# A change to a kernel

A Trainium2 kernel in raw Bass. Each change is traced through the code before it is run; then its result is given, and at the end why.

## The inputs

From the reference program:

~~~python
D_MODEL = 1024
BATCH = 1
SEQ = 2048
DEPTH = 1
DEC_BATCH = 8
DEC_SEQ = 1
PAST_LEN = 4096
PAGE_SIZE = 128
N_META = 16
D_MIX = D_MODEL
D_ATT = D_MIX // 2
D_RNN = D_MIX - D_ATT
HEAD_DIM = 64
N_ATT_HEADS = D_ATT // HEAD_DIM
N_RNN_BLOCKS = 8
RNN_BLOCK = D_RNN // N_RNN_BLOCKS
RNN_CONV = 4
RG_C = 8.0
D_FF = 11 * D_MODEL // 4
FFN_CONV = 3
Q_BLOCK = 128
EPS = 1e-6
ATT_SCALE = HEAD_DIM ** -0.5
FORGET_BIAS_LO = 2.0
FORGET_BIAS_HI = 6.0
D_IN = 3 * D_ATT + N_ATT_HEADS + 2 * D_RNN
SPLIT_IDX = (D_ATT, 2 * D_ATT, 3 * D_ATT, 3 * D_ATT + N_ATT_HEADS, 3 * D_ATT + N_ATT_HEADS + D_RNN)
kernel_name = 'fox_rglru_hymba_decode_step'
~~~

The reference program's inputs, by name, type and shape:

~~~text
x_prompt: float32 [1, 2048, 1024]
x_sample: float32 [8, 1, 1024]
cache_k: float32 [1, 320, 128, 8, 64]
cache_v: float32 [1, 320, 128, 8, 64]
cache_logf: float32 [1, 320, 128, 8]
state_rnn_h: float32 [1, 8, 512]
state_rnn_conv: float32 [1, 8, 3, 512]
state_ffn_conv: float32 [1, 8, 2, 2816]
page_table: int32 [8, 32]
meta_tokens: float32 [16, 1024]
norm_mix: float32 [1, 1024]
w_in: float32 [1, 1024, 2568]
b_forget: float32 [1, 8]
rnn_conv_w: float32 [1, 4, 512]
rnn_conv_b: float32 [1, 512]
w_rg_a: float32 [1, 8, 64, 64]
b_rg_a: float32 [1, 512]
w_rg_x: float32 [1, 8, 64, 64]
b_rg_x: float32 [1, 512]
rg_lambda: float32 [1, 512]
norm_att_out: float32 [1, 512]
norm_rnn_out: float32 [1, 512]
w_out: float32 [1, 1024, 1024]
norm_ffn: float32 [1, 1024]
w_ffn_up: float32 [1, 1024, 5632]
ffn_conv_w: float32 [1, 3, 2816]
ffn_conv_b: float32 [1, 2816]
w_ffn_down: float32 [1, 2816, 1024]
norm_final: float32 [1024]
~~~

## The kernel

This version passes the check below. Parts that the changes do not touch are left out, as marked.

~~~python
from contextlib import ExitStack
import numpy as np
import concourse.bass as bass
from concourse import mybir
F32 = mybir.dt.float32
F32R = mybir.dt.float32r
BF16 = mybir.dt.bfloat16
I32 = mybir.dt.int32
ALU = mybir.AluOpType
ACT = mybir.ActivationFunctionType
AX = mybir.AxisListType
P = 128
DM = 1024
KC = DM // P
DATT = 512
DRNN = 512
NH = 8
# ... lines 18 to 24 left out
NMETA = 16
# ... lines 26 to 29 left out
SEQ = 2048
TPR = NMETA + SEQ
NS = 8
TP = 2080
NB = 5
BW = TP // NB
NT = 17
TAIL = TP - (NT - 1) * P
# ... lines 38 to 161 left out
def build(nc, a, out):
    ctx = ExitStack()
    with ctx:
# ... lines 165 to 222 left out
        FD = sb("FD", [P, NT, 2 * NH], F32, m1f)
# ... lines 224 to 263 left out
        earlier = Vpg[:, 0].rearrange("p b n -> p (b n)")
# ... lines 265 to 304 left out
        gfin = sb("gfin", [P, DM], F32, m4)
        yr = sb("yr", [P, 4], F32, m4)
        yq = sb("yq", [P, 4, KC], F32, m4)
# ... lines 308 to 313 left out
        YT = sb("YT", [P, 4, DM], F32, m4)
# ... lines 315 to 323 left out
        PS = ctx.enter_context(nc.psum_tensor("PS", [P, 8, 512], F32))
# ... lines 325 to 366 left out
        go = sem("go")
# ... lines 368 to 448 left out
        y_tp = sem("y_tp")
        y_tk = sem("y_tk")
        y_sq = sem("y_sq")
        y_rc = sem("y_rc")
        y_nm = sem("y_nm")
        y_st = sem("y_st")
        block = ctx.enter_context(nc.Block())
        @block.sync
        def _(e):
# ... lines 458 to 460 left out
            e.dma_start(xin[0:NMETA, 0], a["meta_tokens"]).then_inc(x_first, 16)
            e.dma_start(xin[NMETA:P, 0], a["x_prompt"][0][0:P - NMETA, :]).then_inc(x_ld[0], 16)
            for t in range(1, NXI):
                e.dma_start(xin[:, t], a["x_prompt"][0][t * P - NMETA:(t + 1) * P - NMETA, :]).then_inc(x_ld[t], 16)
# ... lines 465 to 472 left out
            e.dma_start(xin[0:NMETA, 0], a["x_prompt"][0][SEQ - NMETA:SEQ, :]).then_inc(x_ld[0], 16)
            e.dma_start(xin[NMETA:NMETA + NS, 0], a["x_sample"][:, 0, :]).then_inc(x_last, 16)
# ... lines 475 to 488 left out
            def fetch_values(h, v):
                e.dma_start(VA[:, v, 0:16, 0:HD], vrows[0:SEQ, bass.ds(h * HD, HD)].rearrange("(t p) d -> p t d", p=P))\
                    .then_inc(va_ld[v], 16)
                e.dma_start(VA[0:NMETA, v, 16, 0:HD], vrows[SEQ:TPR, bass.ds(h * HD, HD)]).then_inc(va_ld[v], 16)
# ... lines 493 to 509 left out
            def fetch_keys(s, g):
                e.wait_ge(kpp, 16 * s + g - 3)
                e.sem_inc(go, 1)
                fetch_pages("cache_k", Kpg, kg_ld, s, g)
            def fetch_cached_values(s, g):
                e.wait_ge(vd, 16 * s + g + 1)
                e.sem_inc(go, 1)
                fetch_pages("cache_v", Vpg, vg_ld, s, g)
            def sync_head(i, u, order, more):
                for what, n in order:
# ... lines 520 to 523 left out
                    if what == "values" and more:
                        e.wait_ge(pv, 51 * i + 1)
                        e.sem_inc(go, 1)
                        fetch_values(i + 1, 1 - u)
                    if what == "head" and more > 1:
                        e.wait_ge(prep, 7 * i + 14)
                        e.sem_inc(go, 1)
                        e.wait_ge(dec, i + 3)
                        e.sem_inc(go, 1)
                        fetch_head(i + 2)
                    if what == "query" and more > 1:
                        e.wait_ge(kf, 4 * i + 5)
                        e.sem_inc(go, 1)
# ... lines 537 to 595 left out
            def fetch_v(m, u):
                src = a["w_out"][m] if m < 8 else a["w_up"][(m - 8) // 2, m % 2]
                e.dma_start(VR[:, u], src).then_inc(v_ld[u], 16)
            def fetch_norm(n):
                src = mixT.rearrange("(k p) n -> p k n", p=P)
                if n == 9:
                    e.dma_start(MF[:, 0:4, 9 * HB:TPR], src[:, 0:4, 9 * HB:TPR]).then_inc(mix_ld[n], 16)
                    e.dma_start(MF[:, 4:8, 9 * HB:TP], src[:, 4:8, 9 * HB:TP]).then_inc(mix_ld[n], 16)
                else:
                    e.dma_start(MF[:, :, cols(n, HB)], src[:, :, cols(n, HB)]).then_inc(mix_ld[n], 16)
            def fetch_x2_rows(n, half):
                b, s = n - 10, n % NRS
                src = x2T.rearrange("(k p) n -> p k n", p=P)
# ... lines 609 to 614 left out
                e.dma_start(NR[:, s, 4 * half:4 * half + 4], src[:, 4 * half:4 * half + 4, cols(b, HB)])\
# ... lines 616 to 665 left out
            def fetch_down(n, oc, h):
                if not (isinstance(n, int) and n < 2):
                    e.wait_ge(d_lo, n - 1)
                e.dma_start(DR[:, h], a["w_down"][oc, h]).then_inc(dr_ld[h], 16)
# ... lines 670 to 678 left out
            def fetch_x2(n, oc, j, v):
                if not (isinstance(n, int) and n < 2):
                    e.wait_ge(y_tp, n)
                e.dma_start(YX[:, v], x2T[bass.ds(oc * P, P), cols(j)]).then_inc(yx_ld[v], 16)
# ... lines 683 to 691 left out
            for j in range(NB):
                def sync_pair(i, last=False, fills=((), (), (), ())):
                    n, oc = 16 * j + 4 * i, 2 * i
                    ahead = not (last and j == NB - 1)
                    for c in range(4):
                        if c < 2:
                            fetch_down(n + c + 2, oc + 1, c)
                        elif ahead:
                            fetch_down(n + c + 2, 0 if last else oc + 2, c - 2)
                        if c == 1:
                            fetch_x2(8 * j + oc + 1, oc + 1, j, 1)
                        if c == 3 and ahead:
                            fetch_x2(8 * j + oc + 2, 0 if last else oc + 2, j + 1 if last else j, 0)
# ... lines 705 to 707 left out
                if j == 0:
# ... lines 709 to 715 left out
                    fetch_x2(1, 1, 0, 1)
                    e.dma_start(gfin[:], a["norm_final"][0].partition_broadcast(P)).then_inc(nf_ld, 16)
                    fetch_down(4, 2, 0)
                    fetch_down(5, 2, 1)
                    fetch_x2(2, 2, 0, 0)
                    sync_pair(1)
                else:
                    with e.Fori(0, 2) as i:
# ... lines 724 to 729 stand in the diff
            pool.inc(e.memset(identF[:], 0.0))
            pool.inc(e.memset(epsT[:], EPS))
            pool.settle()
            pool.inc(e.affine_select(out=identF[:], in_=identF[:], compare_op=ALU.not_equal, fill=1.0, base=0,
                                     pattern=[[-1, P]], channel_multiplier=1))
            for m in (identB, maskQ, maskK, onesF, triu, rh0, attS):
                pool.inc(e.memset(m[:], 1.0 if m in (onesF, triu) else 0.0))
            pool.settle()
# ... lines 738 to 745 left out
            def split_w(n, use, u):
# ... lines 747 to 749 left out
                e.sem_inc(go, 1)
# ... lines 751 to 757 left out
            for q in range(4):
                d = slice(q * PAGES, (q + 1) * PAGES)
                pool.inc(e.tensor_tensor(prior[d, d], triu[d, d], identF[d, d], ALU.subtract))
            e.wait_ge(x_tp, NT - NXI)
            e.memset(xin[0:TAIL, 0], 0.0).then_inc(x_pad, 1)
# ... lines 763 to 785 left out
            def prepare(i, v, first=0, last=7):
                own = 7 * i
                K = K0 if i == 0 else Kst2[:]
                if first == 0:
                    e.wait_ge(st_ld, 80 * i + 64)
                for n in range(first, last):
                    e.wait_ge(prep, own + n)
                    e.sem_inc(go, 1)
# ... lines 794 to 808 left out
            def pool_products(s, v, first, last):
                for g in range(first, last):
# ... lines 811 to 817 left out
                    e.sem_inc(go, 1)
                    e.tensor_tensor(prod[:, g % 4], Kpg[:, g % 4], qb[:, v].unsqueeze(1).to_broadcast([P, 2, DATT]),
# ... lines 820 to 876 left out
            e.wait_ge(kpp, 16 * NS)
# ... lines 878 to 880 left out
            def gain_v(m, u):
# ... lines 882 to 884 left out
                e.sem_inc(go, 1)
                gain = gains[:, 0:KC] if isinstance(m, int) and m < 8 else gains[:, KC:2 * KC]
                e.tensor_tensor(VR[:, u], VR[:, u], gain.unsqueeze(2).to_broadcast([P, KC, P]), ALU.mult)                    .then_inc(v_gn, 1)
            def halve_v(m, u):
# ... lines 889 to 893 left out
                e.sem_inc(go, 1)
# ... lines 895 to 909 left out
            def square(k, j, s, first):
# ... lines 911 to 913 left out
                else:
# ... lines 915 to 917 left out
                    e.tensor_tensor(R2[:, cols(j)], R2[:, cols(j)], sqt[:], ALU.add).then_inc(x2_acc, 1)
# ... lines 919 to 964 left out
        def _(e):
# ... lines 966 to 968 left out
            ):
                e.dma_start(dst, src).then_inc(c_ld, 16)
            act0 = Steps(e, a0)
            def mean_square(t, rows=P):
# ... lines 973 to 978 left out
                e.activation(st0[0:rows, s, 1:2], st0[0:rows, s, 0:1], ACT.Sqrt, bias=epsT[0:rows],
                             scale=1.0 / DM).then_inc(x_sq, 1)
            def empty(t, rows=P):
# ... lines 982 to 986 left out
                e.activation(XH[:, :, t * P:t * P + rows], nrm[:, :, 0:rows], ACT.Copy).then_inc(x_ev, 1)
                e.activation(xst[:, u, :, 0:rows], raw[:, :, 0:rows], ACT.Copy).then_inc(x_ev, 1)
# ... lines 989 to 1002 left out
            e.dma_start(rh0[:, :, 0:NS], a["rnn_h"]).then_inc(c_ld, 16)
# ... lines 1004 to 1006 left out
            def take_tail(ev, slot, stored):
                e.wait_ge(t_pe, ev + 2)
                e.wait_ge(t_st[slot], stored + 1)
                e.activation(TS[0:TAIL, slot, 0], PS[0:TAIL, 5, 0:P], ACT.Copy).then_inc(t_ev, 1)
                e.wait_ge(t_ev, ev + 2)
            lp = out["logf_prompt"][0, 0]
            def store_pair(c, forget=False):
                for j in range(NB):
                    store_block(2 * c + 1, j, xrT[bass.ds(c * P, P), :], z_st)
                    if forget and j == 0:
                        e.wait_ge(l_ax, 1)
                        e.activation(FE[:], FE[:], ACT.Exp, scale=-1.0).then_inc(l_ex, 1)
                    if forget and j == 2:
                        e.wait_ge(f_dv, 2)
                        e.dma_start(lp[0:SEQ, :].rearrange("(t p) h -> p t h", p=P), FL[:, 0:16]).then_inc(f_st, 16)
                        e.dma_start(lp[SEQ:TPR, :], FL[0:NMETA, 16]).then_inc(f_st, 16)
                        e.dma_start(out["logf_sample"][0, :, 0, :], FL[NMETA:NMETA + NS, 16]).then_inc(f_st, 16)
                take_tail(c, 0, 32 * c)
                e.dma_start(out["rnn_conv_prompt"][0, 0][:, bass.ds(c * P, P)],
                            TS[NMETA - 3:NMETA, 0, 0]).then_inc(t_st[0], 16)
                e.dma_start(out["rnn_conv_sample"][0][:, 2, bass.ds(c * P, P)],
                            TS[NMETA:NMETA + NS, 0, 0]).then_inc(t_st[0], 16)
                if forget:
# ... lines 1030 to 1032 left out
                    e.activation(sp[:, :, 2], sp[:, :, 1], ACT.Exp, scale=-1.0).then_inc(l_ex, 1)
# ... lines 1034 to 1044 left out
            def take_rows(ev, slot, stored, j, kv, c):
# ... lines 1046 to 1048 left out
                e.activation(TS[0:TAIL, slot, 3], PS[0:TAIL, 5, 3 * P:4 * P], ACT.Copy).then_inc(t_ev, 1)
# ... lines 1050 to 1056 left out
                if j == NB - 1:
                    e.dma_start(one_k[kv][:, f], TS[NMETA:NMETA + NS, slot, 3]).then_inc(t_st[slot], 16)
            def take_states(ev, slot, stored, c):
                e.wait_ge(t_pe, ev + 2)
                e.wait_ge(t_st[slot], stored + 1)
                e.activation(TS[0:TP - TPR + 1, slot, 0], PS[0:TP - TPR + 1, 5, 0:P], ACT.Copy).then_inc(t_ev, 1)
# ... lines 1063 to 1065 left out
                e.dma_start(out["rnn_h_sample"][0][:, f], TS[1:1 + NS, slot, 0]).then_inc(t_st[slot], 16)
            for i in range(2):
# ... lines 1068 to 1073 left out
                for u in range(2):
# ... lines 1075 to 1091 left out
                    e.dma_start(qrow[:, bass.ds(c * P, P)], TS[NMETA:NMETA + NS, slot, 0]).then_inc(t_st[slot], 16)
                    for j in range(NB):
# ... lines 1094 to 1097 left out
                        e.sem_inc(go, 1)
# ... lines 1099 to 1105 left out
                        e.sem_inc(go, 1)
                        e.activation(RW[:, cols(j)], RT[:, 1], ACT.Tanh, bias=sp[:, bass.ds(c, 1), 0],
                                     scale=sp[:, bass.ds(c, 1), 0]).then_inc(r_act, 1)
                        e.activation(RA[:, cols(j)], RT[:, 1], ACT.Exp, bias=sp[:, bass.ds(c, 1), 6],
                                     scale=sp[:, bass.ds(c, 1), 6]).then_inc(r_act, 1)
# ... lines 1111 to 1114 left out
                    e.activation(RW[:], RW[:], ACT.Sqrt, scale=0.25).then_inc(r_act, 1)
# ... lines 1116 to 1126 left out
            e.activation(KA[0:HD, 0], K0[0:HD], ACT.Copy).then_inc(prep, 1)
# ... lines 1128 to 1137 left out
            for g in range(2):
                for b in range(2):
                    e.wait_ge(lf_tp, 8 * g + b + 1)
                    e.activation(xtp[:, 512 * b:512 * b + 512], PS[:, b, :], ACT.Copy).then_inc(lf_ev, 1)
                for b in range(2):
                    e.wait_ge(lf_tp, 8 * g + b + 3)
                    e.activation(earlier[:, 512 * b:512 * b + 512], PS[:, 4 + b, :], ACT.Copy).then_inc(lf_ev, 1)
                for b in range(2):
                    e.wait_ge(lf_tp, 8 * g + b + 5)
                    e.activation(earlT[:, 512 * b:512 * b + 512], PS[:, 6 + b, :], ACT.Copy).then_inc(lf_ev, 1)
                for b in range(2):
                    e.wait_ge(lf_tp, 8 * g + b + 7)
                    e.activation(cwith[:, 4 * b:4 * b + 4, 4 * g:4 * g + 4],
                                 PS[:, 4 + b, :].rearrange("p (h s g) -> p h s g", h=4, g=PAGES), ACT.Copy).then_inc(lf_ev, 1)
            def sample_exp(s, v):
                e.wait_ge(kf, 4 * s + 5)
                e.sem_inc(go, 1)
# ... lines 1155 to 1194 left out
            def act_head(i, u, plan):
                for t, (j, kt, q0, n, kr) in enumerate(TILES):
# ... lines 1197 to 1199 left out
                    e.activation(PT[0:kr, t % 3, 0:n], PS[0:kr, (u + t) % 2, 0:n], ACT.Exp, scale=0.125).then_inc(ex, 1)
                    for what, n in plan[t - 1] if t else ():
# ... lines 1202 to 1208 left out
                        if what == "evict last":
# ... lines 1210 to 1228 left out
            e.wait_ge(de, NS)
# ... lines 1230 to 1236 left out
            def norm_root(n):
# ... lines 1238 to 1240 left out
                e.activation(NG[:, n % 2], PS[:, 5, 0:QW], ACT.Sqrt, bias=epsT[:], scale=2 / DM).then_inc(nrs, 1)
            def norm_high(n):
                c = cols(n, HB)
                e.wait_ge(nst, n + 1)
                e.activation(MH[:, :, c], MF[:, :, c], ACT.Copy).then_inc(nhi, 1)
            def x2_root(j):
                e.wait_ge(nmm, 10 + j + 1)
                e.activation(R2[:, cols(j)], PS[:, 5 + j % 2, 0:BW], ACT.Sqrt, bias=epsT[:], scale=1 / DM)\
                    .then_inc(nrs, 1)
            def x2_high(n):
                e.wait_ge(nr_ld[n % NRS], rows_landed(n))
                e.wait_ge(u_mm, 35 + (n - 10) // 2 + 1)
                e.activation(MH[:, :, cols(n - 10, HB)], NR[:, n % NRS], ACT.Copy).then_inc(nhi, 1)
# ... lines 1254 to 1285 left out
            def act_up(i, u):
# ... lines 1287 to 1290 left out
                for j in range(NB):
# ... lines 1292 to 1294 left out
                    if j == 1:
                        e.wait_ge(tt_pe, f + 2)
                        e.wait_ge(tt_st[u], 32 * i + 1)
                        e.activation(TT[:, u], PS[0:TAIL, 7, 0:P], ACT.Copy).then_inc(tt_ev, 1)
                        e.wait_ge(tt_ev, f + 2)
                        e.dma_start(out["ffn_conv_prompt"][0, 0][:, bass.ds(f * P, P)], TT[NMETA - 2:NMETA, u])\
                            .then_inc(tt_st[u], 16)
                        e.dma_start(out["ffn_conv_sample"][0][:, 1, bass.ds(f * P, P)], TT[NMETA:NMETA + NS, u])\
# ... lines 1303 to 1311 left out
            rows_of = [(m * P, w) for m, w in ((0, P), (1, P), (2, P), (3, TAIL))]
            def split_down(n, h):
# ... lines 1314 to 1316 left out
                e.activation(DH[h][:], DR[:, h], ACT.Copy).then_inc(d_hi, 1)
            def inner_high(j, q):
                f = FH * j + q
                e.wait_ge(gr_ld[f % NGR], inner_landed(f))
                if f >= RING:
                    e.wait_ge(dk, 176 * (j - 1) + (FH * 14 + 2 * (q - 5) + 2 if q >= 5 else 0))
                e.activation(GH[:, f % RING], GR[f % NGR], ACT.Copy).then_inc(gg_hi, 1)
            def take_sum(n, oc, v):
# ... lines 1325 to 1332 stand in the diff
                for m in range(3):
                    e.activation(ysq[:, m], src[:, m], ACT.Square, accum_out=yq[:, m, one])
                e.activation(ysq[0:TAIL, 3], src[0:TAIL, 3], ACT.Square, accum_out=yq[0:TAIL, 3, one]).then_inc(y_tk, 1)
            def final_root(j):
                e.wait_ge(y_rc, 3 * j + 1)
                e.activation(yr[:, 0:3], yr[:, 0:3], ACT.Sqrt, bias=epsT[:], scale=1.0 / DM)
                e.activation(yr[0:TAIL, 3:4], yr[0:TAIL, 3:4], ACT.Sqrt, bias=epsT[0:TAIL], scale=1.0 / DM)\
                    .then_inc(y_sq, 1)
            def final_store(j):
                yp = out["y_prompt"][0]
                for m, (o, w) in enumerate(rows_of):
                    e.wait_ge(y_nm, 4 * j + m + 2)
                    t = j * BW + o - NMETA
                    lo = max(0, -t)
                    hi = min(w, SEQ - t)
                    e.dma_start(yp[t + lo:t + hi, :], YT[lo:hi, m]).then_inc(y_st, 16)
                    if hi < w:
                        e.dma_start(out["y_sample"][:, 0, :], YT[hi:hi + NS, m]).then_inc(y_st, 16)
# ... lines 1351 to 1358 left out
            for j in range(NB):
                def act_pair(i, first=False, last=False, fills=((), (), (), ())):
                    n, oc = 16 * j + 4 * i, 8 * j + 2 * i
                    for c in range(4):
                        if not (j == NB - 1 and last and c == 3) and not (j == 0 and first and c < 2):
                            split_down(n + c + 1, (c + 1) % 2)
                        if c == 1 and not (first and j == 0):
                            take_sum(oc - 1, 7 if first else 2 * i - 1, 1)
                            if first:
                                final_root(j - 1)
# ... lines 1369 to 1375 stand in the diff
                            for q in fills[c]:
                                inner_high(j + 1, q)
                act_pair(0, first=True)
                act_pair(1)
                act_pair(2, fills=FILLS[0])
# ... lines 1381 to 1387 stand in the diff
            for s in tt_st:
                e.wait_ge(s, 16 * FC + 1)
            e.wait_ge(f_st, 96)
        @block.vector
        def _(e):
            e.wait_ge(c_ld, 16 * 5)
            def normalise(t, rows=P):
                s = t % NXI
# ... lines 1396 to 1398 left out
                e.reciprocal(st0[0:rows, s, 2:3], st0[0:rows, s, 1:2]).then_inc(d0, 1)
# ... lines 1400 to 1402 left out
            def low(t, rows=P):
# ... lines 1404 to 1406 left out
                c = slice(t * P, t * P + rows)
# ... lines 1408 to 1411 left out
            for t in range(NT):
                if t + 2 < NT:
                    normalise(t + 2, P if t + 2 < NT - 1 else TAIL)
                low(t, P if t < NT - 1 else TAIL)
            g_steps = Steps(e, dv)
            def half_log1p(z, t, p):
                g_steps.inc(e.tensor_scalar(t, z, 2.0, None, ALU.add))
                g_steps.settle()
                g_steps.inc(e.reciprocal(t, t))
# ... lines 1421 to 1426 left out
                for k in (15, 13, 11, 9, 7, 5, 3):
                    g_steps.settle()
                    g_steps.inc(e.scalar_tensor_tensor(out=p, in0=p, scalar=1.0 / k, in1=t, op0=ALU.add, op1=ALU.mult))
                g_steps.settle()
                g_steps.inc(e.scalar_tensor_tensor(out=p, in0=p, scalar=1.0, in1=z, op0=ALU.add, op1=ALU.mult))
# ... lines 1432 to 1438 left out
            hi, lo = FD[:, :, 0:NH], FD[:, :, NH:2 * NH]
            def log_forget():
# ... lines 1441 to 1443 left out
                e.scalar_tensor_tensor(out=FE[:], in0=FW[:], scalar=-2.0, in1=logit, op0=ALU.mult, op1=ALU.add)\
# ... lines 1445 to 1449 left out
                e.scalar_tensor_tensor(out=FL[:], in0=FL[:], scalar=-2.0, in1=FW[:], op0=ALU.mult, op1=ALU.add)\
                    .then_inc(f_dv, 1)
            def decay_sums():
# ... lines 1453 to 1456 left out
                for h in range(NH):
                    g_steps.inc(e.tensor_tensor_scan(FE[:, 1:NT, h], onesF[:, 0:NT - 1], FT[:, 0:NT - 1, h], 0.0,
                                                     ALU.mult, ALU.add))
                g_steps.settle()
                g_steps.inc(e.tensor_tensor(FE[:], FE[:], within, ALU.add))
                g_steps.settle()
                g_steps.inc(e.tensor_scalar(hi.bitcast(F32R), FE[:], -8.0, None, ALU.mult))
                g_steps.settle()
                e.scalar_tensor_tensor(out=lo.bitcast(F32R), in0=FE[:], scalar=-8.0, in1=hi, op0=ALU.mult,
# ... lines 1466 to 1487 left out
            g_steps.inc(e.tensor_reduce(fsel[:], identF[:].rearrange("p (c n) -> p n c", c=4)[:, 0:NH], AX.X, ALU.add))
# ... lines 1489 to 1492 left out
            for j in range(NB):
                e.wait_ge(g_mm, j + 1)
                e.tensor_scalar(RX[:, 3 + j * BW:3 + (j + 1) * BW], PS[:, FORGET_BANKS[j], 0:BW], bf[:, 0:1], None, ALU.add)\
# ... lines 1496 to 1506 left out
            g_steps.inc(e.scalar_tensor_tensor(out=sp[:, :, 0], in0=sp[:, :, 4], scalar=4.0, in1=sp[:, :, 5],
                                               op0=ALU.mult, op1=ALU.add))
# ... lines 1509 to 1516 left out
            for i in range(2):
                for u in range(2):
# ... lines 1519 to 1525 left out
                    smp = slice(TPR, TPR + NS)
                    for j in range(NB):
# ... lines 1528 to 1533 left out
                        if j == 0:
                            e.wait_ge(r_ld, 16 * c + 16)
                            e.wait_ge(r_act, 22 * c + 1)
                            g_steps.inc(e.tensor_scalar(r[:], x[:, 0:TP], tap(0), tap(4), ALU.mult, ALU.add))
                            g_steps.settle()
                        elif j < 4:
                            g_steps.inc(e.scalar_tensor_tensor(out=r[:], in0=x[:, j:j + TP], scalar=tap(j), in1=r[:],
                                                               op0=ALU.mult, op1=ALU.add))
                            g_steps.settle()
                        else:
# ... lines 1544 to 1551 left out
                            e.scalar_tensor_tensor(out=r[:, smp], in0=x[:, 3 + TPR:3 + TPR + NS], scalar=tap(3),
                                                   in1=r[:, smp], op0=ALU.mult, op1=ALU.add).then_inc(r_conv, 1)
# ... lines 1554 to 1559 left out
                    for j in range(NB):
# ... lines 1561 to 1566 left out
                        e.scalar_tensor_tensor(out=x[:, 3 + j * BW:3 + (j + 1) * BW], in0=RT[:, 0], scalar=1.0,
                                               in1=r[:, cols(j)], op0=ALU.add, op1=ALU.mult).then_inc(r_u, 1)
# ... lines 1569 to 1603 left out
            def piece_max(i, p, banks):
                qt, pc, k0, n, rows, _ = PIECES[p]
                e.wait_ge(mm_mx, 45 * i + p + 1)
                e.tensor_reduce(MP[0:rows, qt, pc:pc + 1], PS[0:rows, banks[p % len(banks)], 0:n], AX.X, ALU.max).then_inc(mx, 1)
                if p == len(PIECES) - 1:
                    e.wait_ge(mx, 45 * i + 45)
                    e.tensor_reduce(MX[:], MP[:], AX.X, ALU.max).then_inc(nm, 1)
                    e.wait_ge(nm, 2 * i + 1)
                    e.tensor_scalar(NM[:, :, HD].bitcast(F32R), MX[:], -1.0, None, ALU.mult).then_inc(nm, 1)
            def page_scores(s, v, g):
                e.wait_ge(kpp, 16 * s + g + 1)
                e.tensor_reduce(sc[:, v, 1 + 2 * g:3 + 2 * g, :], prod[:, g % 4].rearrange("p b (h d) -> p b h d", d=HD), AX.X,
                                ALU.add).then_inc(kd, 1)
            def new_bias(g):
# ... lines 1618 to 1621 left out
                e.tensor_tensor(cb[0:1, own, 0, :], cnew[0:1, own], PS[0:1, 6, 0:4 * NH].rearrange("p (h s) -> p s h", s=4),
                                ALU.add).then_inc(cb_ok, 1)
# ... lines 1624 to 1636 left out
            def scores_end(s, v):
# ... lines 1638 to 1644 left out
                e.tensor_reduce(scw[0:1, v, 0, :], knb[:, v].rearrange("p (h d) -> p h d", d=HD), AX.X, ALU.add).then_inc(kf, 1)
# ... lines 1646 to 1649 left out
                e.tensor_reduce(mloc[:, v], sc[:, v].rearrange("p g h -> p h g"), AX.X, ALU.max).then_inc(kf, 1)
            def sample_top(s, bank):
                e.wait_ge(mr, 2 * s + 2)
                e.tensor_reduce(mtop[:], PS[0:NH, bank, 0:P], AX.X, ALU.max).then_inc(kq, 1)
# ... lines 1654 to 1660 left out
            def sample_sums(s, v):
                e.wait_ge(de, s + 1)
                e.tensor_reduce(dsum[:, v], sc[:, v].rearrange("p g h -> p h g"), AX.X, ALU.add).then_inc(dn, 1)
                e.wait_ge(dn, 2 * s + 1)
                e.tensor_copy(dwide[:, v].rearrange("p (a h) -> p a h", h=NH),
                              dsum[:, v].unsqueeze(1).to_broadcast([P, P // NH, NH])).then_inc(dn, 1)
            def dve_head(i, u, plan):
                def invert(i, rows, w):
                    e.wait_ge(rd_ld, 48 * i + 16)
                    e.reciprocal(RD[0:rows, 1, 0:w], RD[0:rows, 0, 0:w]).then_inc(rd, 1)
# ... lines 1671 to 1706 left out
            def sample_invert(s):
                e.wait_ge(df, s + 2)
                e.reciprocal(dinv[:], PS[:, 7, 0:1]).then_inc(od_s, 1)
            def sample_divide(s):
# ... lines 1711 to 1714 left out
                e.sem_inc(go, 1)
                e.scalar_tensor_tensor(out=od[:], in0=PS[:, 7, :], scalar=dinv[:, 0:1], in1=headmask[:],
                                       op0=ALU.mult, op1=ALU.mult).then_inc(od_s, 1)
            def sample_keep(s):
                e.wait_ge(av, s + 1)
                e.tensor_copy(attS[:, :, bass.ds(s, 1)], PS[:, 7, 0:4].unsqueeze(2)).then_inc(at_s, 1)
# ... lines 1721 to 1725 left out
            at = slice((NB - 1) * BW, TPR)
            e.wait_ge(pv, 51 * NH + 1)
            e.reciprocal(AO[HD:HD + 1, 0, 0:LASTP], PS[HD:HD + 1, 4 + NB % 2, 0:LASTP]).then_inc(rd, 1)
# ... lines 1729 to 1733 left out
            e.wait_ge(at_s, NS + 1)
            e.wait_ge(on, 5 * NH + 5)
            e.wait_ge(kf, 4 * NS + 1)
            e.wait_ge(dn, 2 * NS)
# ... lines 1738 to 1741 left out
            def norm_invert(n):
                e.wait_ge(nrs, n + 1)
                e.reciprocal(NG[:, n % 2], NG[:, n % 2]).then_inc(nrc, 1)
            def norm_apply(n):
# ... lines 1746 to 1748 left out
                e.tensor_tensor(x, x, gain.unsqueeze(2).to_broadcast([P, 2, KC // 2, HB]), ALU.mult).then_inc(nst, 1)
# ... lines 1750 to 1754 left out
            def add_first_residual(k):
# ... lines 1756 to 1758 left out
                e.tensor_tensor(XS[:, s], XS[:, s], PS[:, s, 0:BW], ALU.add).then_inc(u_ev, 1)
            def add_residual(m, j):
                e.wait_ge(u_mm, 5 * m + j + 1)
                e.wait_ge(xs_ld[j], 16 * m + 16)
                e.tensor_tensor(XS[:, j], XS[:, j], PS[:, j, 0:BW], ALU.add).then_inc(u_ev, 1)
# ... lines 1764 to 1767 left out
            def x2_invert(j):
                e.wait_ge(nrs, 10 + j + 1)
                e.reciprocal(R2[:, cols(j)], R2[:, cols(j)]).then_inc(nrc, 1)
# ... lines 1771 to 1801 left out
            with e.Fori(0, FC // 2) as i:
                g_steps.start(i, 2 * (2 * NB + 3 + NB))
                for u in range(2):
# ... lines 1805 to 1810 left out
                    def convolve(j):
# ... lines 1812 to 1817 left out
                        g_steps.inc(e.tensor_scalar(d, x[:, o:o + BW], tap(0), tap(3), ALU.mult, ALU.add))
                        g_steps.settle()
                        g_steps.inc(e.scalar_tensor_tensor(out=d, in0=x[:, o + 1:o + 1 + BW], scalar=tap(1), in1=d,
                                                           op0=ALU.mult, op1=ALU.add))
                        g_steps.settle()
                        ins = e.scalar_tensor_tensor(out=d, in0=x[:, o + 2:o + 2 + BW], scalar=tap(2), in1=d,
                                                     op0=ALU.mult, op1=ALU.add)
                        if j == NB - 1:
                            g_steps.inc(ins)
                            d = d[:, LASTP:LASTP + NS]
                            g_steps.settle()
                            g_steps.inc(e.tensor_scalar(d, state(0), tap(0), tap(3), ALU.mult, ALU.add))
                            g_steps.settle()
                            g_steps.inc(e.scalar_tensor_tensor(out=d, in0=state(1), scalar=tap(1), in1=d,
                                                               op0=ALU.mult, op1=ALU.add))
                            g_steps.settle()
                            ins = e.scalar_tensor_tensor(out=d, in0=x[:, 2 + TPR:2 + TPR + NS], scalar=tap(2), in1=d,
                                                         op0=ALU.mult, op1=ALU.add)
# ... lines 1836 to 1860 left out
            e.wait_ge(gcv, 5 * FC + 1)
            rows_of = [(m * P, w) for m, w in ((0, P), (1, P), (2, P), (3, TAIL))]
            def inner_low(j, q):
                f = FH * j + q
                e.wait_ge(gg_hi, f + 1)
                e.tensor_tensor(GL[:, f % RING], GR[f % NGR], GH[:, f % RING].bitcast(F32), ALU.subtract)\
                    .then_inc(gg_lo, 1)
            def add_x2(n, v):
# ... lines 1869 to 1874 stand in the diff
                e.wait_ge(y_sq, j + 1)
                e.reciprocal(yr[:, 0:3], yr[:, 0:3]).then_inc(y_rc, 1)
                e.reciprocal(yr[0:TAIL, 3:4], yr[0:TAIL, 3:4]).then_inc(y_rc, 1)
                e.wait_ge(y_rc, 3 * j + 3)
                e.wait_ge(nf_ld, 16)
                for m, (o, w) in enumerate(rows_of):
                    e.scalar_tensor_tensor(out=YT[0:w, m], in0=YT[0:w, m], scalar=yr[0:w, m:m + 1], in1=gfin[0:w],
                                           op0=ALU.mult, op1=ALU.mult).then_inc(y_nm, 1)
            e.memset(yq[:], 0.0).then_inc(y_nm, 1)
            for q in range(FH):
                inner_low(0, q)
            for j in range(NB):
                def dve_pair(i, first=False, fills=((), (), (), ())):
                    oc = 8 * j + 2 * i
                    for c in range(4):
                        if j < NB - 1:
# ... lines 1891 to 1906 stand in the diff
            def turn(t, rows=P):
                u = t % 2
                e.wait_ge(x_hn, t + 1)
                if t >= 2:
                    e.wait_ge(x_ev, 2 * t - 2)
                    e.wait_ge(x_lo, t - 1)
                for src, b in ((hn[0:rows, t % NHN], 4 * u + 2), (xin[0:rows, t % NXI], 4 * u)):
                    for k in range(KC):
                        mm = e.transpose(PS[:, b + k // 4, (k % 4) * P:(k % 4) * P + rows],
                                         src[:, k * P:(k + 1) * P], identF[0:rows, 0:rows])
                mm.then_inc(x_tp, 1)
            for t in range(NT):
                turn(t, P if t < NT - 1 else TAIL)
            def project(n, u, j, hi, lo, w_hi_t, w_lo_t):
                e.wait_ge(g_ev, 5 * n + j + 1)
                for k in range(KC):
                    for q, (w, x) in enumerate(((w_hi_t, hi), (w_hi_t, lo), (w_lo_t, hi))):
# ... lines 1924 to 1968 left out
            def tail(j, c):
                if j == 0:
# ... lines 1971 to 1974 left out
                    e.transpose(PS[0:TAIL, 5, 0:P], ZS[:, NB - 1, 3 * P:BW], identF[:]).then_inc(t_pe, 1)
# ... lines 1976 to 1983 left out
            for i in range(2):
                for u in range(2):
# ... lines 1986 to 1994 left out
                    def after_k(j):
                        if j == 0:
                            e.wait_ge(g_ev, 5 * n + 10)
                            e.wait_ge(t_ev, ev + 1)
                            e.transpose(PS[0:TAIL, 5, 0:P], ZS[:, NB - 1, 3 * P:BW], identF[:]).then_inc(t_pe, 1)
# ... lines 2000 to 2017 left out
                    e.sem_inc(go, 1)
# ... lines 2019 to 2040 left out
            def maxima_rows(i, g):
# ... lines 2042 to 2045 left out
                e.sem_inc(go, 1)
# ... lines 2047 to 2091 left out
            def turn_max(s, v, bank):
# ... lines 2093 to 2095 left out
                e.sem_inc(go, 1)
                e.transpose(PS[0:NH, bank, 0:P], mloc[:, v], identF[:]).then_inc(mr, 1)
            def spread_max(s, bank):
                e.wait_ge(kq, 2 * s + 2)
                e.sem_inc(go, 1)
                e.matmul(PS[:, bank, P:P + NH], onesF[0:NH, :], mdiag[:], start=True, stop=True).then_inc(mr, 1)
            def pe_head(i, u, plan):
# ... lines 2103 to 2127 left out
                def weight_sum():
                    e.wait_ge(dn, 2 * i + 2)
                    e.wait_ge(at_s, i + 1)
                    e.sem_inc(go, 1)
                    e.matmul(PS[:, 7, 0:1], dwide[:, u], onesF[:, 0:1], start=True, stop=True).then_inc(df, 1)
                def pages(g):
# ... lines 2134 to 2140 left out
                    if ends:
                        e.wait_ge(va_ld[u], 24 * (i - u) + 48)
                        e.sem_inc(go, 1)
# ... lines 2144 to 2187 left out
            e.wait_ge(df, NS + 1)
            e.wait_ge(av, NS)
# ... lines 2190 to 2260 left out
            def values_chunk(f, u):
                e.wait_ge(v_lo, 2 * f + 10)
                for j in range(NB):
                    dense(9 + 2 * f, 1, j)
                    if j == 0:
                        e.wait_ge(u_ev, 5 * (8 + 2 * f) + 10)
                        e.wait_ge(tt_ev, f + 1)
                        e.sem_inc(go, 1)
                        e.transpose(PS[0:TAIL, 7, 0:P], GP[u][:, 2 + TP - TAIL:2 + TP], identF[:]).then_inc(tt_pe, 1)
# ... lines 2270 to 2272 left out
                    f = 2 * i + u + 1
                    e.wait_ge(v_lo, 2 * f + 9)
                    for j in range(NB):
                        dense(8 + 2 * f, 0, j)
                    values_chunk(f, 1 - u)
            e.wait_ge(v_lo, 51)
            for j in range(NB):
# ... lines 2280 to 2289 stand in the diff
                mm.then_inc(y_tp, 1)
            for j in range(NB):
                def pe_pair(i, first=False):
                    n, oc = 16 * j + 4 * i, 8 * j + 2 * i
                    for c in range(4):
                        v, h = c // 2, c % 2
                        e.wait_ge(d_lo, n + c + 1)
                        if h == 0 and not (first and j == 0):
                            e.wait_ge(y_ev, oc + v - 1)
                        for k in range(FH):
                            kk = FH * h + k
                            if first and v == 0 and kk % 2 == 0:
                                e.wait_ge(gg_lo, FH * j + kk // 2 + 1)
                            r, m = (FH * j + kk // 2) % RING, kk % 2
                            e.matmul(PS[:, v, 0:full(j)], DH[h][:, k], GH[:, r, m, 0:full(j)], start=(kk == 0), stop=False)
                            e.matmul(PS[:, v, 0:full(j)], DH[h][:, k], GL[:, r, m, 0:full(j)], start=False, stop=False)
# ... lines 2306 to 2318 stand in the diff
    ("rnn_h_prompt", (1, 1, DRNN)), ("rnn_conv_prompt", (1, 1, 3, DRNN)), ("ffn_conv_prompt", (1, 1, 2, DFF)),
    ("k_sample", (1, NS, 1, NH, HD)), ("v_sample", (1, NS, 1, NH, HD)), ("logf_sample", (1, NS, 1, NH)),
    ("rnn_h_sample", (1, NS, DRNN)), ("rnn_conv_sample", (1, NS, 3, DRNN)), ("ffn_conv_sample", (1, NS, 2, DFF)),
]
def chunked(w):
    rows, columns = w.shape
    return w.reshape(rows // P, P, columns // P, P).transpose(2, 1, 0, 3)
def lay_out(x):
# ... lines 2327 to 2346 left out
    o["rnn_state"] = x["state_rnn_conv"][0].reshape(NS, 3, 4, P).transpose(3, 2, 1, 0)
    o["rnn_h"] = x["state_rnn_h"][0].reshape(NS, 4, P).transpose(2, 1, 0)
    rows = [x["ffn_conv_w"][0][j] for j in range(3)] + [x["ffn_conv_b"][0]]
    o["ffn_table"] = np.stack(rows).reshape(4, FC, P).transpose(2, 1, 0)
    o["ffn_state"] = x["state_ffn_conv"][0].reshape(NS, 2, FC, P).transpose(3, 2, 1, 0)
# ... lines 2352 to 2371 left out
~~~

## The check

Each version is built for the chip and then run in the instruction-level simulator with its race detector on. The run must end, and the outputs must be finite and agree with the reference within bounds. A version can fail by a data race, a semaphore race, a deadlock, NaN or inf, wrong values, a read of memory that it has not written, or a refusal by the build. The simulator fills memory that was never written with NaN and refuses most reads of bytes that still belong to an earlier tile.

## Change 1, to the kernel above

~~~diff
--- before.py
+++ after.py
@@ -724,6 +724,10 @@
                         sync_pair(i)
                 sync_pair(2, False, FILLS[0])
                 sync_pair(3, True, FILLS[1])
+            last = (NB - 1) * BW - NMETA
+            for m in range(2):
+                e.wait_ge(y_nm, 4 * NB + 6 + m)
+                e.dma_start(out["y_prompt"][0][last + m * P:last + m * P + P, :], YT[:, m]).then_inc(y_st, 16)
         @block.gpsimd
         def _(e):
             pool = Steps(e, c_pool)
@@ -1325,8 +1329,9 @@
                 e.wait_ge(y_tp, n + 2)
                 e.sem_inc(go, 1)
                 src = PS[:, 4 + v, :].rearrange("p (m n) -> p m n", n=P)
-                e.activation(YT[:, 0:3, bass.ds(oc * P, P)], src[:, 0:3], ACT.Copy)
-                e.activation(YT[0:TAIL, 3, bass.ds(oc * P, P)], src[0:TAIL, 3], ACT.Copy)
+                if n < 8 * (NB - 1):
+                    e.activation(YT[:, 0:3, bass.ds(oc * P, P)], src[:, 0:3], ACT.Copy)
+                    e.activation(YT[0:TAIL, 3, bass.ds(oc * P, P)], src[0:TAIL, 3], ACT.Copy)
                 one = bass.ds(oc, 1)
                 e.wait_ge(y_tk, n + 1)
                 e.sem_inc(go, 1)
@@ -1369,7 +1374,7 @@
                         if c == 2 and first and j:
                             final_store(j - 1)
                         if c == 3:
-                            if first and j:
+                            if first and 0 < j < NB - 1:
                                 e.wait_ge(y_st, 64 * j)
                             take_sum(oc, 2 * i, 0)
                         if j < NB - 1:
@@ -1381,7 +1386,16 @@
                 act_pair(3, last=True, fills=FILLS[1])
             take_sum(8 * NB - 1, 7, 1)
             final_root(NB - 1)
-            final_store(NB - 1)
+            last = (NB - 1) * BW - NMETA
+            e.wait_ge(y_rc, 3 * NB)
+            e.wait_ge(y_nm, 4 * NB + 5)
+            for m in (2, 3):
+                w = rows_of[m][1]
+                e.activation(YT[0:w, m], YT[0:w, m], ACT.Copy, scale=yr[0:w, m:m + 1]).then_inc(y_sq, 1)
+                e.wait_ge(y_sq, NB + m - 1)
+                hi = min(w, SEQ - last - m * P)
+                e.dma_start(out["y_prompt"][0][last + m * P:last + m * P + hi, :], YT[0:hi, m]).then_inc(y_st, 16)
+            e.dma_start(out["y_sample"][:, 0, :], YT[hi:hi + NS, 3]).then_inc(y_st, 16)
             e.wait_ge(y_st, 64 * NB + 16)
             for s in go_st:
                 e.wait_ge(s, 16 * NB * FC // 2 + 1)
@@ -1869,6 +1883,25 @@
                 e.wait_ge(dk, 22 * n + 22)
                 e.wait_ge(yx_ld[v], yx0 + 8 * (n - v) + 16)
                 e.tensor_tensor(YX[:, v], YX[:, v], PS[:, v, 0:BW], ALU.add).then_inc(y_ev, 1)
+            def scale_sum(n, oc, v):
+                e.wait_ge(y_tk, n + 2)
+                src = PS[:, 4 + v, :].rearrange("p (m n) -> p m n", n=P)
+                c = slice(oc * P, oc * P + P)
+                if oc == 0:
+                    e.wait_ge(y_st, 64 * (NB - 1))
+                e.tensor_tensor(YT[:, 0:3, c], src[:, 0:3], gfin[:, c].unsqueeze(1).to_broadcast([P, 3, P]), ALU.mult)
+                e.tensor_tensor(YT[0:TAIL, 3, c], src[0:TAIL, 3], gfin[0:TAIL, c], ALU.mult).then_inc(y_nm, 1)
+            def last_apply():
+                e.wait_ge(y_tk, 8 * NB + 1)
+                e.tensor_reduce(yr[:], yq[:], AX.X, ALU.add).then_inc(y_rc, 1)
+                scale_sum(8 * NB - 1, 7, 1)
+                e.wait_ge(y_sq, NB)
+                e.reciprocal(yr[:, 0:3], yr[:, 0:3]).then_inc(y_rc, 1)
+                e.reciprocal(yr[0:TAIL, 3:4], yr[0:TAIL, 3:4]).then_inc(y_rc, 1)
+                e.wait_ge(y_rc, 3 * NB)
+                e.wait_ge(y_nm, 4 * NB + 5)
+                for m in range(2):
+                    e.tensor_scalar(YT[:, m], YT[:, m], yr[:, m:m + 1], None, ALU.mult).then_inc(y_nm, 1)
             def final_apply(j):
                 e.wait_ge(y_tk, 8 * j + 9)
                 e.tensor_reduce(yr[:], yq[:], AX.X, ALU.add).then_inc(y_rc, 1)
@@ -1891,16 +1924,20 @@
                             for q in fills[c]:
                                 inner_low(j + 1, q)
                         if c == 1:
+                            if j == NB - 1 and not first:
+                                scale_sum(oc - 1, 2 * i - 1, 1)
                             add_x2(oc, 0)
                             if first and j:
                                 final_apply(j - 1)
                         if c == 3:
+                            if j == NB - 1:
+                                scale_sum(oc, 2 * i, 0)
                             add_x2(oc + 1, 1)
                 dve_pair(0, first=True)
                 dve_pair(1)
                 dve_pair(2, fills=FILLS[0])
                 dve_pair(3, fills=FILLS[1])
-            final_apply(NB - 1)
+            last_apply()
         @block.tensor
         def _(e):
             e.wait_ge(c_pool, 3)
@@ -2280,10 +2317,13 @@
                 dense(50, 0, j)
             values_chunk(21, 1)
             e.wait_ge(tt_pe, FC + 1)
-            def turn_sum(n, v):
+            def turn_sum(n, v, scaled=False):
                 e.wait_ge(y_ev, n + 1)
                 if not (isinstance(n, int) and n < 2):
                     e.wait_ge(y_tk, n)
+                if scaled:
+                    e.sem_inc(go, 1)
+                    e.wait_ge(y_nm, n - 8 * (NB - 1) + 4 * NB - 4)
                 e.sem_inc(go, 1)
                 for m, (o, w) in enumerate(seg(0)):
                     mm = e.transpose(PS[0:w, 4 + v, m * P:(m + 1) * P], YX[:, v, o:o + w], identF[:])
@@ -2306,13 +2346,13 @@
                             e.matmul(PS[:, v, 0:full(j)], DL[h][:, k], GH[:, r, m, 0:full(j)], start=False, stop=(kk == FC - 1))\
                                 .then_inc(dk, 1)
                         if c == 0 and not (first and j == 0):
-                            turn_sum(oc - 1, 1)
+                            turn_sum(oc - 1, 1, j == NB - 1 and not first)
                         if c == 2:
-                            turn_sum(oc, 0)
+                            turn_sum(oc, 0, j == NB - 1 and not first)
                 pe_pair(0, True)
                 with e.Fori(1, 4) as i:
                     pe_pair(i)
-            turn_sum(8 * NB - 1, 1)
+            turn_sum(8 * NB - 1, 1, True)
 _OUTS = [
     ("y_prompt", (1, SEQ, DM)), ("y_sample", (NS, 1, DM)),
     ("k_prompt", (1, 1, TPR, NH, HD)), ("v_prompt", (1, 1, TPR, NH, HD)), ("logf_prompt", (1, 1, TPR, NH)),
~~~

### Trace

1. Hunks in order.
- SP tail: two stores of `YT[:, m]`, m = 0, 1, behind `y_nm` ≥ 26 + m; each adds 16 to `y_st`.
- ACT `take_sum`: the copies into `YT` are skipped for n ≥ 32; the `Square` reads of bank 4+v stay.
- ACT `act_pair`: the `y_st` ≥ 64j wait is dropped for j = 4.
- ACT tail: `final_store(4)` is replaced by scaling of `YT` m = 2, 3 with `scale=yr`, two new `y_sq` increments and three stores.
- DVE: new `scale_sum` (reads PSUM bank 4+v and `gfin`, writes `YT`, increments `y_nm`) and `last_apply`.
- DVE `dve_pair`: calls of `scale_sum` for j = 4; `last_apply` replaces `final_apply(4)`.
- PE `turn_sum`: a wait on `y_nm` ≥ n − 16 when `scaled`; the flag is passed at three calls.

2. Counts of `y_nm`. The memset gives 1, and each `final_apply(j)` gives 4, so the value is 17 after `final_apply(3)`; the old wait `4*j + m + 2` for j = 3, m = 3 is 17 and agrees. For j = 4 the DVE order is: i = 0, c = 1: `add_x2(32)`, `final_apply(3)`; c = 3: `scale_sum(32,0,0)` → 18, `add_x2(33)`; i = 1, c = 1: `scale_sum(33,1,1)` → 19, `add_x2(34)`; c = 3: `scale_sum(34)` → 20; on to `scale_sum(38)` → 24. In `last_apply`, `scale_sum(39)` → 25, and the two `tensor_scalar` → 26, 27. So `scale_sum(n)` gives n − 14. The waits `4*NB + 5` = 25 and `4*NB + 6 + m` = 26, 27 match. Only DVE increments `y_nm`.

3. Can PE overwrite bank 4+v while `scale_sum` reads it? `turn_sum(n)` reuses the bank of n − 2 and needs `y_nm` ≥ (n − 2) − 14 = n − 16. The code waits n − 32 + 20 − 4 = n − 16. Calls for j = 4: first pair `turn_sum(31)`, `turn_sum(32)` unscaled; i = 1: `turn_sum(33)` waits 17 (bank of 31, never scaled; 17 comes before `add_x2(33)`), `turn_sum(34)` waits 18; i = 3: 37 waits 21, 38 waits 22; final 39 waits 23, which is `scale_sum(37)`. Each bank reuse is held by the right reader; the increment sits on the second `tensor_tensor`, and DVE is a FIFO queue, so the first read is ahead of it.

4. Is the bank written, and ACT finished with it, when `scale_sum(n)` reads? `take_sum(n)` waits `y_tp` ≥ n + 2 and `y_tk` ≥ n + 1, and PE waits `y_tk` ≥ n for the bank of n − 2; these fit a base of 1, so `take_sum(n)` yields n + 2. The passing `final_apply(j)` waits 8j + 9, which is n = 8j + 7: consistent. `scale_sum` waits `y_tk` ≥ n + 2, after ACT's last `Square`. The Trainium skill (PSUM — Partial Sum Buffer) states that reads from two engines in one bank and quadrant collide too; this wait keeps them apart, and `take_sum(n+2)` touches the bank again only after `turn_sum(n+2)`. Bank 4+v differs from bank v used by `add_x2`.

5. Is there a cycle? `scale_sum(n)` needs `take_sum(n)`, which needs `turn_sum(n)`, which needs `add_x2(n)` (`y_ev` ≥ n + 1), earlier on DVE. PE for j = 4, pair i = 1: c = 0 waits `y_ev` ≥ 33 (`add_x2(32)`), matmuls of 34, `turn_sum(33)`, c = 1 matmuls finish 34, c = 2 waits `y_ev` ≥ 34, then `turn_sum(34)` needs `add_x2(34)`. DVE reaches `add_x2(34)` after `scale_sum(33)`, which needs `take_sum(33)` in ACT pair 1 at c = 1, preceded by `split_down(n+1)`, `split_down(n+2)` with n = 68. The waits of `split_down` are left out. ACT's order is unchanged, and `turn_sum(33)` precedes PE's c = 1; chunk 70 into `DH[0]` follows the matmuls of chunk 68, done before `turn_sum(33)`. `take_sum(34)` follows `split_down(72)`, which follows chunk 70, issued before `turn_sum(34)`. `scale_sum(34)` precedes `add_x2(35)`, first needed by `turn_sum(35)`, later than `turn_sum(34)`. The chain closes without a loop.

6. `YT` reuse. `final_store(3)` runs on ACT at c = 2 of the first pair, behind `y_nm` 14..17 from `final_apply(3)`. `scale_sum(32)` with oc = 0 waits `y_st` ≥ 256. Blocks 0..3: for j = 3, m = 3, t = 1616, hi = 32 = w, so four stores each, 16 stores, 256. No other store on `y_st` is issued until 25, so 256 means all landed. The removed ACT wait guarded only the copies that are gone. Later `scale_sum` calls stand behind it on DVE.

7. `gfin`: `final_apply(0)` already waited `nf_ld` ≥ 16 on DVE. Operands: one PSUM input and one SBUF input, fp32, both starting at partition 0; the broadcast has shape [P, 3, P]. `src[0:TAIL, 3]` is what the transpose of width 32 wrote. All eight column blocks oc = 0..7 are written for m = 0..2 and for rows 0:32 of m = 3.

8. `yr`, `y_rc`, `y_sq`. `y_rc` is 12 after `final_apply(3)`; the reduce in `last_apply`, behind `y_tk` ≥ 41, gives 13; `final_root(4)` waits 13 and brings `y_sq` to 5; DVE waits `y_sq` ≥ 5, reciprocals give 14, 15; both engines wait 15. The reduce overwrites `yr`, last read by the `final_apply(3)` ops whose completion (17) is implied through the stores and `y_st` ≥ 256. Could the new `y_sq` increments meet DVE's wait of 5 early? They sit behind `y_rc` ≥ 15, which follows that wait. ACT then waits NB + m − 1 = 6 for m = 2 and 7 for m = 3, its own activations, before each store.

9. Tail accesses. DVE's `tensor_scalar` on `YT[:, 0:2]` waits `y_nm` ≥ 25, covering its own writes; ACT works on m = 2, 3 behind the same value: disjoint bytes. `yr[:, 2]` is valid on 128 rows, `yr[0:32, 3]` on 32. `ACT.Copy` with a pointer scale: the Trainium skill (ScalarE: Activation LUTs) gives scale as an immediate or a per-partition pointer for ACTIVATE in general; bias is left at its default. The value is (x·gfin)·rstd against (x·rstd)·gfin, a rounding difference.

10. Rows and final count. last = 1664 − 16 = 1648. SP stores 1648..1904; m = 2: hi = min(128, 144) = 128, rows 1904..2032; m = 3: hi = 16, rows 2032..2048; the sample takes `YT[16:24, 3]`, issued after the wait of 7. Stores: 2 + 3 = 5, total 256 + 80 = 336 = 64·5 + 16, the full sum, so the final wait covers the SP stores too.

11. Weighing. No race, cycle or miscount appears in the printed lines. The riskiest new access is DVE's read of bank 4+v in `scale_sum`, closed by `e.wait_ge(y_tk, n + 2)` before it and by `e.wait_ge(y_nm, n - 8 * (NB - 1) + 4 * NB - 4)` after it. A residual risk is a builder refusal of the scaled `Copy` or of the register-valued wait in `Fori`. The forecast is a pass.

Verdict before the run: it passes the check (chance of passing: 82 in 100).

### Result

The version passed the check. It also gave the right result on a Trainium2 chip.

## Why change 1 passed

A near version failed with a data race:

~~~text
PsumBankConflict: PSUM bank conflict (core 0): DVE READ(PS) and the earlier Activation READ(PS) both use PSUM bank 4, partitions 0-31, and nothing orders them: the earlier instruction is Activation instruction #1754 and engine DVE is only synchronized with Activation instructions through #1744.
Prior Instruction I-13893 : ACT Activation out=[dt.float32@ysq_set+384:[[512, 32], [1, 128]], dt.float32@yq_set+24:[[32, 32], [1, 1]]] in=[dt.float32@PS_set+2432:[[4096, 32], [1, 128]], 0, 1, 0] func=ActivationFunctionType.Square  update:S[y_tk]++1
[cut]
~~~

From that version to this one:

~~~diff
--- before.py
+++ after.py
@@ -1885,5 +1885,5 @@
                 e.tensor_tensor(YX[:, v], YX[:, v], PS[:, v, 0:BW], ALU.add).then_inc(y_ev, 1)
             def scale_sum(n, oc, v):
-                e.wait_ge(y_tp, n + 2)
+                e.wait_ge(y_tk, n + 2)
                 src = PS[:, 4 + v, :].rearrange("p (m n) -> p m n", n=P)
                 c = slice(oc * P, oc * P + P)
@@ -1895,4 +1895,5 @@
                 e.wait_ge(y_tk, 8 * NB + 1)
                 e.tensor_reduce(yr[:], yq[:], AX.X, ALU.add).then_inc(y_rc, 1)
+                scale_sum(8 * NB - 1, 7, 1)
                 e.wait_ge(y_sq, NB)
                 e.reciprocal(yr[:, 0:3], yr[:, 0:3]).then_inc(y_rc, 1)
@@ -1937,5 +1938,4 @@
                 dve_pair(2, fills=FILLS[0])
                 dve_pair(3, fills=FILLS[1])
-            scale_sum(8 * NB - 1, 7, 1)
             last_apply()
         @block.tensor
~~~

The riskiest new access is DVE's read of PSUM bank 4+v in `scale_sum`, because ACT's `Square` ops in `take_sum` read the same bank. The Trainium skill (PSUM — Partial Sum Buffer) states the rule. Two engines on one bank and quadrant at once raise a collision error, even when both only read.

`e.wait_ge(y_tk, n + 2)` keeps them apart. `y_tk` rises on the last `Square` of `take_sum(n)`, which itself waited `y_tp` ≥ n + 2.

The near version waited `e.wait_ge(y_tp, n + 2)`. That orders DVE after the transpose only, so ACT and DVE are released by the same count. The message agrees with the page and names that last `Square`:
- `PS_set+2432` = 4·512 + 384, which is bank 4, m = 3, on 32 partitions.
- `yq_set+24` = 3·8 + 0, which is oc = 0.
- It carries `S[y_tk]++1`.

The DVE side is cut, but it is likely a `tensor_tensor` of `scale_sum(32, 0, 0)`. In the original kernel the same `Square` stood safely, since in the printed lines of this phase ACT alone read these banks. A chip run of the near version: not run.

On the other side, PE's wait on `y_nm` ≥ n − 16 holds the next transpose into the bank, because `scale_sum(n − 2)` yields n − 16.

The trace in hindsight. Step 4 decided it by tying `y_tk` ≥ n + 2 to ACT's last `Square` and citing the read-against-read collision. The counts recompute: `scale_sum(n)` gives n − 14, and `y_st` ends at 256 + 80 = 336.

Step 4 inferred the base of 1 for `y_tk` from the printed waits, since the lines that set it are left out. Step 5 guessed the left-out waits of `split_down`. Step 6 did not check `yq`, which `take_sum(32)` rewrites. The wait on `y_rc` ≥ 10 in `final_root(3)` covers it.

The result settles the open doubts. The scaled `Copy` and the `y_nm` wait inside `Fori` build, and the run ends.

To carry over. When a change adds a second engine as a reader of a PSUM bank, check that it waits on the first reader's completion count, not only on the producer's. Check too that the next PE write into that bank waits on both readers.
